# Hand-over from the mixer's output projection to the Strassen feed-forward: late-token norms, first weight loads, operand preparation, and pacing of the down projection

A Trainium2 kernel in Tile, reviewed for correctness before it was run.

## The reference

~~~python
import jax, jax.numpy as jnp
from jax import lax
import numpy as np
D_MODEL = 1024
BATCH = 1
SEQ = 1024
DEPTH = 1
N_META = 16
HEAD_DIM = 64
MIX_WIDTH = D_MODEL
W_A = MIX_WIDTH // 2
W_B = MIX_WIDTH - W_A
N_HEADS_A = W_A // HEAD_DIM
N_HEADS_B = W_B // HEAD_DIM
CONV_A_WIDTH = 3
CONV_B_WIDTH = 31
IN_PROJ_WIDTH = 3 * W_A + 2 * W_B
D_FF = ((8 * D_MODEL // 3 + 255) // 256) * 256
RMS_EPS = 1e-6
LN_EPS = 1e-5
kernel_name = "hybrid_shortconv_conformer_block"
def rms_norm(x, g):
    xf = x.astype(jnp.float32)
    y = xf * lax.rsqrt(jnp.mean(xf * xf, axis=-1, keepdims=True) + RMS_EPS)
    return (y * g.astype(jnp.float32)).astype(x.dtype)
def layer_norm(x, g, b):
    xf = x.astype(jnp.float32)
    mu = jnp.mean(xf, axis=-1, keepdims=True)
    var = jnp.mean(jnp.square(xf - mu), axis=-1, keepdims=True)
    y = (xf - mu) * lax.rsqrt(var + LN_EPS)
    return (y * g.astype(jnp.float32) + b.astype(jnp.float32)).astype(x.dtype)
def causal_depthwise_conv(u, w):
    k = w.shape[0]
    return lax.conv_general_dilated(
        u, w[:, None, :].astype(u.dtype),
        window_strides=(1,), padding=[(k - 1, 0)],
        dimension_numbers=("NWC", "WIO", "NWC"),
        feature_group_count=u.shape[-1])
def mixer(xn, w_in, conv_a_w, conv_b_w, conv_b_bias, ln_b_gain, ln_b_bias, w_out):
    h = jnp.einsum("btd,de->bte", xn, w_in)
    b_gate, c_gate, h_a, glu_val, glu_gate = jnp.split(
        h, [W_A, 2 * W_A, 3 * W_A, 3 * W_A + W_B], axis=-1)
    y_a = b_gate * causal_depthwise_conv(c_gate * h_a, conv_a_w)
    g = glu_val * jax.nn.sigmoid(glu_gate)
    z = causal_depthwise_conv(g, conv_b_w) + conv_b_bias.astype(g.dtype)
    y_b = jax.nn.silu(layer_norm(z, ln_b_gain, ln_b_bias))
    y = jnp.concatenate([y_a, y_b], axis=-1)
    return jnp.einsum("bte,ed->btd", y, w_out)
def swiglu(xn, w_gate, w_up, w_down):
    a = jnp.einsum("btd,df->btf", xn, w_gate)
    u = jnp.einsum("btd,df->btf", xn, w_up)
    return jnp.einsum("btf,fd->btd", jax.nn.silu(a) * u, w_down)
def setup_inputs(seed: int = 0) -> dict:
    key = jax.random.key(seed)
    ks = jax.random.split(key, 20)
    f32 = jnp.float32
    def nrm(k, shape, scale):
        return jax.random.normal(k, shape, f32) * scale
    def gain(k, n):
        return jnp.ones((DEPTH, n), f32) + 0.05 * jax.random.normal(k, (DEPTH, n), f32)
    return {
        "x": jax.random.normal(ks[0], (BATCH, SEQ, D_MODEL), f32),
        "meta_tokens": nrm(ks[1], (N_META, D_MODEL), 1.0),
        "pre_mix_norm": gain(ks[2], D_MODEL),
        "w_in": nrm(ks[3], (DEPTH, D_MODEL, IN_PROJ_WIDTH), D_MODEL ** -0.5),
        "conv_a_w": nrm(ks[4], (DEPTH, CONV_A_WIDTH, W_A), CONV_A_WIDTH ** -0.5),
        "conv_b_w": nrm(ks[5], (DEPTH, CONV_B_WIDTH, W_B), CONV_B_WIDTH ** -0.5),
        "conv_b_bias": nrm(ks[6], (DEPTH, W_B), 0.02),
        "ln_b_gain": gain(ks[7], W_B),
        "ln_b_bias": nrm(ks[8], (DEPTH, W_B), 0.02),
        "w_out": nrm(ks[9], (DEPTH, MIX_WIDTH, D_MODEL), MIX_WIDTH ** -0.5),
        "post_mix_norm": gain(ks[10], D_MODEL),
        "pre_ffn_norm": gain(ks[11], D_MODEL),
        "w_gate": nrm(ks[12], (DEPTH, D_MODEL, D_FF), D_MODEL ** -0.5),
        "w_up": nrm(ks[13], (DEPTH, D_MODEL, D_FF), D_MODEL ** -0.5),
        "w_down": nrm(ks[14], (DEPTH, D_FF, D_MODEL), D_FF ** -0.5),
        "post_ffn_norm": gain(ks[15], D_MODEL),
    }
def reference(x, meta_tokens, pre_mix_norm, w_in, conv_a_w, conv_b_w, conv_b_bias,
              ln_b_gain, ln_b_bias, w_out, post_mix_norm, pre_ffn_norm,
              w_gate, w_up, w_down, post_ffn_norm):
    b = x.shape[0]
    meta = jnp.broadcast_to(meta_tokens[None].astype(x.dtype), (b, N_META, x.shape[-1]))
    h = jnp.concatenate([meta, x], axis=1)
    for l in range(DEPTH):
        mix = mixer(rms_norm(h, pre_mix_norm[l]), w_in[l], conv_a_w[l], conv_b_w[l],
                    conv_b_bias[l], ln_b_gain[l], ln_b_bias[l], w_out[l])
        h = h + rms_norm(mix, post_mix_norm[l])
        ff = swiglu(rms_norm(h, pre_ffn_norm[l]), w_gate[l], w_up[l], w_down[l])
        h = h + rms_norm(ff, post_ffn_norm[l])
    return h[:, N_META:, :]
_drawn_inputs = setup_inputs
def setup_inputs(seed=0):
    import zlib
    import numpy as np
    out = dict(_drawn_inputs(seed))
    spreads = {}
    factors = {'conv_b_bias': 3.372, 'ln_b_bias': 6.503}
    for name, (base, spread) in spreads.items():
        noise = np.random.default_rng([zlib.crc32(name.encode()), seed]).standard_normal(out[name].shape)
        drawn = base * np.exp(spread * noise) if base else spread * noise
        out[name] = __import__('jax').numpy.asarray(drawn.astype(out[name].dtype))
    for name, factor in factors.items():
        out[name] = (out[name] * factor).astype(out[name].dtype)
    return out
~~~

## The kernel before

This version passed the check below.

~~~python
from contextlib import ExitStack
import concourse.bass as bass
import concourse.tile as tile
from concourse import mybir
from concourse.masks import make_identity
from concourse._compat import with_exitstack
F32 = mybir.dt.float32
F32R = mybir.dt.float32r
I32 = mybir.dt.int32
AF = mybir.ActivationFunctionType
ALU = mybir.AluOpType
PSUM = bass.MemoryType.PSUM
P = 128
D = 1024
SEQ = 1024
META = 16
PAD = 4
TT = PAD + META + SEQ
T3 = TT // 3
CA = 3
CB = 31
TC = SEQ + CA - 1
C3 = TC // 3
G0 = CB - 1 - META - PAD
DFF = 2816
KD = D // P
NF = DFF // P
NP = NF // 2
HALF = SEQ // 2
RMS_EPS = 1e-6
LN_EPS = 1e-5
MAGIC = 1597463007.0
RSCALE = -1.0 / 8192.0
LOW = 2000
HEAD = (1, 6, 7, 7)
O_MIX = 0
O_CA = O_MIX + KD
O_CB = O_CA + 4 * CA
O_CBB = O_CB + 4 * CB
O_LG = O_CBB + 4
O_LB = O_LG + 4
NPAR = O_LB + 4
@with_exitstack
def hybrid_block(ctx: ExitStack, tc: tile.TileContext, xT, x, w_in, w_out, w_gate, w_up, w_down, par, g_post, g_ffn, g_out, out):
    nc = tc.nc
    const = ctx.enter_context(tc.tile_pool(name="const", bufs=1))
    dram = ctx.enter_context(tc.tile_pool(name="dram", bufs=1, space=bass.MemoryType.DRAM))
    wp = ctx.enter_context(tc.tile_pool(name="wp", bufs=3))
    xg = ctx.enter_context(tc.tile_pool(name="xg", bufs=8))
    sm = ctx.enter_context(tc.tile_pool(name="sm", bufs=2))
    tp = ctx.enter_context(tc.tile_pool(name="tp", bufs=5))
    pa = ExitStack()
    aux = pa.enter_context(tc.tile_pool(name="aux", bufs=2, space=PSUM))
    ident = const.tile([P, P], F32, name="ident")
    make_identity(nc, ident)
    pw = aux.tile([P, 512], F32, tag="a", name="warm")
    for i in range(12):
        nc.tensor.matmul(pw[:, :P], ident, ident, start=True, stop=True)
    ones = const.tile([P, P], F32, name="ones")
    nc.vector.memset(ones, 1.0 / 512.0)
    pr = const.tile([P, NPAR], F32, name="pr")
    def big(name, dt=F32R, pool=None):
        return (pool or xg).tile([P, 2 * TT if pool is None else 4 * HALF], dt, tag="x", name=name)
    def blocks(t):
        return t[:, : 4 * HALF].rearrange("p (a b) -> p a b", a=4)
    def load_unit(src, name):
        ws = wp.tile([P, D], F32, tag="ws", name=f"ws_{name}", bufs=3)
        nc.sync.dma_start(ws, src)
        return ws
    def split_unit(ws, name, eng=None):
        wh = wp.tile([P, D], F32R, tag="wh", name=f"wh_{name}")
        wl = wp.tile([P, D], F32R, tag="wl", name=f"wl_{name}")
        nc.scalar.copy(wh, ws)
        (eng or nc.gpsimd).tensor_tensor(wl, ws, wh.bitcast(F32), op=ALU.subtract)
        return wh, wl
    def unit(src, name, eng=None):
        return split_unit(load_unit(src, name), name, eng)
    def mm3(o, lh, ll, rh, rl, start, stop, again=False):
        nc.tensor.matmul(o, lh, rh, start=start, stop=False, skip_group_check=again)
        nc.tensor.matmul(o, lh, rl, start=False, stop=False, skip_group_check=again)
        nc.tensor.matmul(o, ll, rh, start=False, stop=stop, skip_group_check=again)
    def rsqrt_n(ss, inv_n, eps, n, name, more=None):
        v = sm.tile([P, 16], F32, tag="v", name=f"v_{name}")
        b = sm.tile([P, 16], I32, tag="b", name=f"b_{name}")
        s = sm.tile([P, 16], F32, tag="s", name=f"s_{name}")
        t = sm.tile([P, 16], F32, tag="tt", name=f"t_{name}")
        v, b, s, t = v[:, :n], b[:, :n], s[:, :n], t[:, :n]
        nc.vector.tensor_scalar(v, ss, inv_n, eps, op0=ALU.mult, op1=ALU.add)
        if more is not None:
            nc.vector.tensor_scalar(v, more, inv_n, v, op0=ALU.mult, op1=ALU.add)
        nc.vector.tensor_scalar(b, v.bitcast(I32), 1, None, op0=ALU.logical_shift_right)
        nc.vector.tensor_scalar(s.bitcast(I32), b, -1.0, MAGIC, op0=ALU.mult, op1=ALU.add)
        for k in (3.0, 12.0, 768.0):
            if n == 1:
                nc.vector.tensor_scalar(t, s, v, s, op0=ALU.mult, op1=ALU.mult)
            else:
                nc.vector.tensor_tensor(t, s, s, op=ALU.mult)
                nc.vector.tensor_tensor(t, t, v, op=ALU.mult)
            nc.vector.scalar_tensor_tensor(s, t, k, s, op0=ALU.subtract, op1=ALU.mult)
        return s
    p1 = ExitStack()
    ya = ExitStack()
    yap = ya.enter_context(tc.tile_pool(name="yap", bufs=8, side="right"))
    gp = p1.enter_context(tc.tile_pool(name="gp", bufs=4))
    ct = p1.enter_context(tc.tile_pool(name="ct", bufs=2))
    ps1 = p1.enter_context(tc.tile_pool(name="ps1", bufs=2, space=PSUM))
    def units_in(m):
        return w_in[m]
    M_B, M_C, M_H, M_V, M_G = 0, 4, 8, 12, 16
    nc.scalar.dma_start(pr, par)
    xhb = [big(f"xh{j}").rearrange("p (a b) -> p a b", a=2) for j in range(4)]
    xlb = [big(f"xl{j}").rearrange("p (a b) -> p a b", a=2) for j in range(4)]
    for t in xhb + xlb:
        nc.gpsimd.memset(t[:, :, :PAD].bitcast(F32), 0.0)
    xh = [xhb[k // 2][:, k % 2, :] for k in range(KD)]
    xl = [xlb[k // 2][:, k % 2, :] for k in range(KD)]
    def load_x(k):
        t = tp.tile([P, TT], F32, tag="t", name=f"xs{k}")[:, PAD:]
        nc.sync.dma_start(t, xT[k])
        return t
    w0 = {}
    for n in ("g0", "v0"):
        w0[n] = [wp.tile([P, D], dt, tag=tag, name=f"{tag}_in_{n}", bufs=3) for dt, tag in ((F32, "ws"), (F32R, "wh"), (F32R, "wl"))]
    def load_w0(n, m, c):
        nc.sync.dma_start(w0[n][0][:, c], units_in(m)[:, c])
    def split_w0(n, c):
        ws, wh, wl = w0[n]
        nc.scalar.copy(wh[:, c], ws[:, c])
        nc.vector.tensor_tensor(wl[:, c], ws[:, c], wh[:, c].bitcast(F32), op=ALU.subtract)
    sa = [gp.tile([P, G0 + TT], F32, tag="g", name=f"sa{j}")[:, G0 + PAD :] for j in range(2)]
    def split_x(k):
        h, l, t = xh[k][:, PAD:], xl[k][:, PAD:], xs[k]
        g = pr[:, O_MIX + k : O_MIX + k + 1]
        nc.scalar.activation(h, t, AF.Copy, scale=g)
        nc.vector.scalar_tensor_tensor(l, t, g, h.bitcast(F32), op0=ALU.mult, op1=ALU.subtract)
    def square_x(k):
        t = xs[k]
        if k < 2:
            nc.scalar.activation(sa[k], t, AF.Square)
        else:
            nc.scalar.activation(t, t, AF.Square)
            j = int(k in (3, 5))
            (nc.vector, nc.gpsimd)[j].tensor_tensor(sa[j], sa[j], t, op=ALU.add)
    xs = {}
    cut = [slice(0, 2 * P), slice(2 * P, D)]
    for j in range(2):
        load_w0("g0", M_G, cut[j])
        xs[j] = load_x(j)
        load_w0("v0", M_V, cut[j])
    for k in range(2, KD):
        xs[k] = load_x(k)
    for j in range(2):
        split_w0("g0", cut[j])
        split_x(j)
        split_w0("v0", cut[j])
    for k in range(KD):
        if k >= 2:
            split_x(k)
        square_x(k)
    wg0, wv0 = w0["g0"][1:], w0["v0"][1:]
    pg0 = ps1.tile([P, 3, 512], F32, tag="p", name="p_g0")
    pv0 = ps1.tile([P, 3, 512], F32, tag="p", name="p_v0")
    def mm_k(p, w, k, t0, n, parts):
        ks = slice(k * P, (k + 1) * P)
        for j in range(parts):
            ts_ = slice(t0 + j * n, t0 + (j + 1) * n)
            mm3(p[:, j, :n], w[0][:, ks], w[1][:, ks], xh[k][:, ts_], xl[k][:, ts_], k == 0, k == KD - 1)
    for k in range(KD):
        mm_k(pg0, wg0, k, 0, T3, 3)
        mm_k(pv0, wv0, k, 0, T3, 3)
    NT = SEQ // P
    ss = aux.tile([P, 512], F32, tag="a", name="ss_x")
    nc.vector.tensor_tensor(sa[0], sa[0], sa[1], op=ALU.add)
    for i in range(NT + 1):
        c = slice(META + i * P, META + (i + 1) * P) if i < NT else slice(0, META)
        nc.tensor.matmul(ss[: c.stop - c.start, i : i + 1], sa[0][:, c], ones[:, :1], start=True, stop=True)
    sx = sm.tile([P, 16], F32, tag="sx", name="sx")
    nc.gpsimd.memset(sx, 1.0)
    nc.vector.tensor_copy(sx[:, :NT], ss[:, :NT])
    nc.vector.tensor_copy(sx[:META, NT : NT + 1], ss[:META, NT : NT + 1])
    rx = rsqrt_n(sx[:, : NT + 1], 512.0 / D, RMS_EPS, NT + 1, "x")
    rB = gp.tile([P, TT], F32, tag="rB", name="rB", bufs=1)
    nc.gpsimd.memset(rB[:, :PAD], 0.0)
    for i0, i1 in ((NT, NT + 1), (0, 4), (4, 8)):
        pb = aux.tile([P, 512], F32, tag="a", name=f"pb_x{i0}")
        for i in range(i0, i1):
            n = P if i < NT else META
            nc.tensor.transpose(pb[:, (i - i0) * P : (i - i0) * P + n], rx[:n, i : i + 1].broadcast_to([n, P]), ident[:n, :n])
        n = META if i0 == NT else 512
        o = PAD if i0 == NT else PAD + META + i0 * P
        nc.scalar.activation(rB[:, o : o + n], pb[:, :n], AF.Copy, scale=RSCALE)
    r2 = gp.tile([P, TT], F32, tag="r2", name="r2", bufs=1)
    nc.gpsimd.tensor_tensor(r2, rB, rB, op=ALU.mult)
    rB3 = rB.rearrange("p (a b) -> p a b", a=3)
    gpad = []
    def glu(a, pgt, pvt, first):
        sg = tp.tile([P, TT], F32, tag="t", name=f"sg{a}")
        sg3 = sg.rearrange("p (a b) -> p a b", a=3)
        if first:
            nc.scalar.copy(sg3, pgt[:, :, :T3])
            vs = tp.tile([P, TT], F32, tag="t", name=f"vs{a}")
            nc.scalar.copy(vs.rearrange("p (a b) -> p a b", a=3), pvt()[:, :, :T3])
            nc.vector.tensor_tensor(sg, sg, rB, op=ALU.mult)
        else:
            nc.vector.tensor_tensor(sg3, pgt[:, :, :T3], rB3, op=ALU.mult)
        nc.scalar.activation(sg, sg, AF.Sigmoid)
        nc.gpsimd.tensor_tensor(sg, sg, rB, op=ALU.mult)
        gt = gp.tile([P, G0 + TT], F32, tag="g", name=f"g{a}")
        nc.gpsimd.memset(gt[:, :G0], 0.0)
        if first:
            nc.vector.tensor_tensor(gt[:, G0:], vs, sg, op=ALU.mult)
        else:
            nc.vector.tensor_tensor(gt[:, G0:].rearrange("p (a b) -> p a b", a=3), pvt()[:, :, :T3], sg3, op=ALU.mult)
        gpad.append(gt)
    z = [gp.tile([P, SEQ], F32, tag="z", name=f"z{a}") for a in range(4)]
    wb = lambda a, j: pr[:, O_CB + a * CB + j : O_CB + a * CB + j + 1]
    def conv_head(a):
        nc.scalar.activation(z[a], gpad[a][:, 0:SEQ], AF.Identity, scale=wb(a, 0), bias=pr[:, O_CBB + a : O_CBB + a + 1])
        for j in range(1, HEAD[a]):
            t = ct.tile([P, SEQ], F32, tag="ct", name=f"ct{a}{j}")
            nc.scalar.activation(t, gpad[a][:, j : j + SEQ], AF.Copy, scale=wb(a, j))
            nc.gpsimd.tensor_tensor(z[a], z[a], t, op=ALU.add)
    def conv_tail(pieces, psum=True):
        if psum:
            acc = [aux.tile([P, 512], F32, tag="a", name=f"acc{a}{hf}") for a, hf in pieces]
        else:
            acc = [z[a][:, hf * HALF : (hf + 1) * HALF] for a, hf in pieces]
        first = min(HEAD[a] for a, hf in pieces)
        for j in range(first, CB):
            for (a, hf), p in zip(pieces, acc):
                if j < HEAD[a]:
                    continue
                o = z[a][:, hf * HALF : (hf + 1) * HALF]
                s = gpad[a][:, hf * HALF + j : hf * HALF + j + HALF]
                nc.vector.scalar_tensor_tensor(o if j == CB - 1 else p, s, wb(a, j), o if j == HEAD[a] else p, op0=ALU.mult, op1=ALU.add)
    yh, yl = [None] * 8, [None] * 8
    yb = {}
    def chunk_sum(t, src):
        nc.vector.tensor_tensor(t, src(0), src(1), op=ALU.add)
        nc.vector.tensor_tensor(t, t, src(2), op=ALU.add)
        nc.vector.tensor_tensor(t, t, src(3), op=ALU.add)
        return t
    def spread(col, name):
        pb = aux.tile([P, 512], F32, tag="a", name=f"pb_{name}")
        for i in range(4):
            nc.tensor.transpose(pb[:, i * P : (i + 1) * P], col[:, i : i + 1].broadcast_to([P, P]), ident)
        return pb
    def layer_norm(hf):
        hs = slice(hf * HALF, (hf + 1) * HALF)
        zs = chunk_sum(ct.tile([P, SEQ], F32, tag="ct", name=f"zs{hf}")[:, :HALF], lambda a: z[a][:, hs])
        pm = aux.tile([P, 512], F32, tag="a", name=f"pm{hf}")
        nc.tensor.matmul(pm, ones, zs, start=True, stop=True)
        sq = [ct.tile([P, SEQ], F32, tag="ct", name=f"sq{hf}{i}") for i in range(2)]
        for a in range(4):
            nc.vector.tensor_tensor(z[a][:, hs], z[a][:, hs], pm, op=ALU.subtract)
            nc.scalar.activation(sq[a // 2][:, (a % 2) * HALF : (a % 2 + 1) * HALF], z[a][:, hs], AF.Square)
        vs = chunk_sum(sq[0][:, :HALF], lambda a: sq[a // 2][:, (a % 2) * HALF : (a % 2 + 1) * HALF])
        pst = aux.tile([P, 512], F32, tag="a", name=f"pst{hf}")
        for i in range(4):
            nc.tensor.matmul(pst[:, i : i + 1], vs[:, i * P : (i + 1) * P], ones[:, :1], start=True, stop=True)
        var = sm.tile([P, 16], F32, tag="var", name=f"var{hf}")
        nc.vector.tensor_copy(var[:, :4], pst[:, :4])
        r = rsqrt_n(var[:, :4], 1.0, LN_EPS, 4, f"ln{hf}")
        pv = spread(r, f"r{hf}")
        for a in range(4):
            if yh[4 + a] is None:
                if a % 2 == 0:
                    for j in "hl":
                        yb[j] = big(f"yb{j}{a}")[:, : 2 * SEQ].rearrange("p (a b) -> p a b", a=2)
                yh[4 + a] = yb["h"][:, a % 2, :]
                yl[4 + a] = yb["l"][:, a % 2, :]
            zz = z[a][:, hs]
            nc.vector.scalar_tensor_tensor(zz, zz, RSCALE, pv, op0=ALU.mult, op1=ALU.mult)
            nc.scalar.activation(zz, zz, AF.Silu, scale=pr[:, O_LG + a : O_LG + a + 1], bias=pr[:, O_LB + a : O_LB + a + 1])
            nc.scalar.copy(yh[4 + a][:, hs], zz)
            nc.vector.tensor_tensor(yl[4 + a][:, hs], zz, yh[4 + a][:, hs].bitcast(F32), op=ALU.subtract)
    def later():
        return tc.high_priority(offset=-LOW)
    glu(0, pg0, lambda: pv0, True)
    with later():
        conv_head(0)
    def proj(m, name, t0, n, parts):
        w = unit(units_in(m), name)
        p = ps1.tile([P, 3, 512], F32, tag="p", name=f"p_{name}")
        for k in range(KD):
            mm_k(p, w, k, t0, n, parts)
        return p
    def background(a):
        with later():
            conv_head(a)
            if a == 1:
                conv_tail([(0, 0), (0, 1)])
            elif a == 2:
                conv_tail([(1, 0), (2, 0)])
            elif a == 3:
                conv_tail([(3, 0), (1, 1)])
    for a in range(1, 4):
        pgt = proj(M_G + a, f"in_g{a}", 0, T3, 3)
        glu(a, pgt, lambda: proj(M_V + a, f"in_v{a}", 0, T3, 3), False)
        background(a)
    T0 = PAD + META
    rC = r2[:, T0 - CA + 1 :]
    rS = rB[:, T0:]
    for a in range(4):
        pc = proj(M_C + a, f"in_c{a}", T0 - CA + 1, C3, 3)
        cs = tp.tile([P, TT], F32, tag="t", name=f"cs{a}")[:, :TC]
        cs3 = cs.rearrange("p (a b) -> p a b", a=3)
        nc.scalar.copy(cs3, pc[:, :, :C3])
        nc.gpsimd.tensor_tensor(cs, cs, rC, op=ALU.mult)
        ph = proj(M_H + a, f"in_h{a}", T0 - CA + 1, C3, 3)
        nc.vector.tensor_tensor(cs3, ph[:, :, :C3], cs3, op=ALU.mult)
        wa = lambda j: pr[:, O_CA + a * CA + j : O_CA + a * CA + j + 1]
        cv = tp.tile([P, TT], F32, tag="t", name=f"cv{a}")[:, :SEQ]
        nc.scalar.activation(cv, cs[:, 0:SEQ], AF.Copy, scale=wa(0))
        for j in range(1, CA):
            u = tp.tile([P, TT], F32, tag="t", name=f"u{a}{j}")[:, :SEQ]
            nc.scalar.activation(u, cs[:, j : j + SEQ], AF.Copy, scale=wa(j))
            nc.gpsimd.tensor_tensor(cv, cv, u, op=ALU.add)
        nc.gpsimd.tensor_tensor(cv, cv, rS, op=ALU.mult)
        pb = proj(M_B + a, f"in_b{a}", T0, HALF, 2)
        cv2 = cv.rearrange("p (a b) -> p a b", a=2)
        nc.vector.tensor_tensor(cv2, pb[:, 0:2, :], cv2, op=ALU.mult)
        h = yap.tile([P, SEQ], F32R, tag="y", name=f"yh{a}")
        l = yap.tile([P, SEQ], F32R, tag="y", name=f"yl{a}")
        nc.scalar.copy(h, cv)
        nc.vector.tensor_tensor(l, cv, h.bitcast(F32), op=ALU.subtract)
        yh[a], yl[a] = h, l
        if a == 1:
            layer_norm(0)
            with later():
                conv_tail([(2, 1), (3, 1)], psum=False)
    gB = {}
    for name, src in (("post", g_post), ("ffn", g_ffn)):
        t = tp.tile([P, TT], F32, tag="t", name=f"gB_{name}")[:, :D]
        nc.scalar.dma_start(t, src.broadcast_to([P, D]))
        nc.scalar.mul(t, t, RSCALE)
        gB[name] = t
    layer_norm(1)
    p1.close()
    bp = ctx.enter_context(tc.tile_pool(name="bp", bufs=2))
    p2 = ExitStack()
    hp = p2.enter_context(tc.tile_pool(name="hp", bufs=4))
    ps2 = pa.enter_context(tc.tile_pool(name="ps2", bufs=6, space=PSUM))
    jp = ya.enter_context(tc.tile_pool(name="jp", bufs=2))
    hd = [dram.tile([P, D], F32, tag=f"hd{i}", name=f"hd{i}") for i in range(KD)]
    def leave_psum(i, p):
        jk = jp.tile([P, D], F32, tag="jk", name=f"jk{i}")
        s1 = sm.tile([P, 16], F32, tag="s1", name=f"s1_{i}", bufs=3)
        for q in range(2):
            d = slice(q * 512, (q + 1) * 512)
            sq = jp.tile([P, 512], F32, tag="sq", name=f"sq{i}{q}")
            nc.scalar.activation(sq, p[q], AF.Square, accum_out=s1[:, q : q + 1])
            nc.vector.tensor_tensor(jk[:, d], p[q], gB["post"][:, d], op=ALU.mult)
        return jk, s1
    def post_mix(i, jk, s1):
        h = hp.tile([P, D], F32, tag="h", name=f"h{i}")
        nc.sync.dma_start(h, x[i * P : (i + 1) * P, :])
        r1 = rsqrt_n(s1[:, 0:1], 1.0 / D, RMS_EPS, 1, f"pm{i}", s1[:, 1:2])
        nc.vector.scalar_tensor_tensor(h, jk, r1, h, op0=ALU.mult, op1=ALU.add)
        nc.sync.dma_start(hd[i], h)
        return h
    raw = {}
    def ffn_norm(i, h):
        n = tp.tile([P, TT], F32, tag="t", name=f"hn{i}")[:, :D]
        s2 = sm.tile([P, 16], F32, tag="s2", name=f"s2_{i}")
        nc.scalar.activation(n, h, AF.Square, accum_out=s2[:, 0:1])
        r2 = rsqrt_n(s2[:, 0:1], 1.0 / D, RMS_EPS, 1, f"pf{i}")
        nc.vector.scalar_tensor_tensor(n, h, r2, gB["ffn"], op0=ALU.mult, op1=ALU.mult)
        return n
    def turn(i, n):
        c = slice((i % 4) * P, (i % 4 + 1) * P)
        for q in range(2):
            pt = aux.tile([P, 512], F32, tag="a", name=f"pt{i}_{q}")
            for k in range(4):
                nc.tensor.transpose(pt[:, k * P : (k + 1) * P], n[:, (4 * q + k) * P : (4 * q + k + 1) * P], ident)
            p4 = pt.rearrange("p (a b) -> p a b", a=4)
            nc.scalar.copy(raw[q, i // 4][:, :, c], p4)
            if (q, i // 4) == (0, 0):
                nc.vector.tensor_copy(B11[0][:, :, c], p4)
                nc.vector.tensor_tensor(B11[1][:, :, c], p4, B11[0][:, :, c].bitcast(F32), op=ALU.subtract)
    B11 = [blocks(big(f"B11{j}", pool=bp)) for j in "hl"]
    for q, t in ((0, 0), (1, 1), (0, 1), (1, 0)):
        raw[q, t] = blocks(big(f"raw{q}{t}", F32))
    for grp in ((0, 1, 2), (3, 4, 5), (6, 7)):
        pm = {i: [ps2.tile([P, 512], F32, tag="p", name=f"po{i}{q}") for q in range(2)] for i in grp}
        for k in range(KD):
            w = unit(w_out[k], f"o{grp[0]}_{k}")
            for i in grp:
                c = slice(i * P, (i + 1) * P)
                for q in range(2):
                    d = slice(q * 512, (q + 1) * 512)
                    mm3(pm[i][q], yh[k][:, c], yl[k][:, c], w[0][:, d], w[1][:, d], k == 0, k == KD - 1)
        left = {i: leave_psum(i, pm[i]) for i in grp}
        if grp[-1] < KD - 1:
            for i in grp:
                turn(i, ffn_norm(i, post_mix(i, *left[i])))
    order_ = ExitStack()
    order_.enter_context(tc.manual_schedule())
    late = {i: post_mix(i, *left[i]) for i in grp}
    late = {i: ffn_norm(i, late[i]) for i in grp}
    ya.close()
    p2.close()
    rp = ctx.enter_context(tc.tile_pool(name="rp", bufs=5, side="right", reuse_waits="tile"))
    st = ctx.enter_context(tc.tile_pool(name="st", bufs=13, reuse_waits="tile"))
    psf = None
    def bank(name):
        return (psf or ps2).tile([P, 512], F32, tag="p", name=name)
    def piece(name):
        return st.tile([P, 512], F32, tag="s", name=name)
    def add(o, a, b, eng=None):
        (eng or nc.vector).tensor_tensor(o, a, b, op=ALU.add)
    def sub(o, a, b, eng=None):
        (eng or nc.vector).tensor_tensor(o, a, b, op=ALU.subtract)
    def mul(o, a, b, eng=None):
        (eng or nc.vector).tensor_tensor(o, a, b, op=ALU.mult)
    n_ops = [0]
    def operand(src, name):
        t = wp.tile([P, 2, 512], F32R, tag=("wh", "wl")[n_ops[0] % 2], name=f"op_{name}")
        n_ops[0] += 1
        nc.scalar.copy(t[:, 0, :], src)
        sub(t[:, 1, :], src, t[:, 0, :].bitcast(F32))
        return t
    def split_big(src, name, pools):
        o = [blocks(big(f"{name}{j}", pool=p)) for j, p in zip("hl", pools)]
        for h in range(2):
            s = slice(2 * h, 2 * h + 2)
            nc.scalar.copy(o[0][:, s, :], src[:, s, :])
            sub(o[1][:, s, :], src[:, s, :], o[0][:, s, :].bitcast(F32))
        return o
    def halves(f, o, a, b):
        for h in range(2):
            s = slice(2 * h, 2 * h + 2)
            f(o[:, s, :], a[:, s, :], b[:, s, :])
    names = ("A11", "A12", "A22", "S1", "S2", "S3", "S4")
    gd = {n: [dram.tile([P, 512], F32, tag=f"gd{n}_{j}", name=f"gd{n}_{j}") for j in range(NP)] for n in names}
    class Pair:
        def __init__(self, j):
            self.j, self.w, self.pb, self.v = j, [], {}, {}
            for m, src in enumerate((w_gate, w_up)):
                u = []
                for i in range(2):
                    if (m + i) % 2:
                        t = tp.tile([P, TT], F32, tag="t", name=f"u{j}{m}{i}")[:, :D]
                    else:
                        t = wp.tile([P, D], F32, tag="ws", name=f"u{j}{m}{i}")
                    nc.sync.dma_start(t, src[i * NP + j])
                    u.append(t)
                self.w.append((u[0][:, :512], u[0][:, 512:], u[1][:, :512], u[1][:, 512:]))
        def a_side(self, n, m):
            a11, a12, a21, a22 = self.w[m]
            if n == 1:
                s = a11
            elif n == 6:
                s1 = self.v["S1", m] = piece(f"S1{self.j}{m}")
                add(s1, a21, a22)
                sub(a21, a11, a21)
                sub(a11, s1, a11)
                s = a11
            elif n == 2:
                s = a12
            elif n == 5:
                s = self.v["S1", m]
            elif n == 7:
                s = a21
            elif n == 3:
                sub(a12, a12, a11)
                s = a12
            else:
                s = a22
            return operand(s, f"{n}_{self.j}{m}")
        def product(self, n, ops):
            where = {1: "x1", 2: "x1", 6: "y1", 5: "y2", 7: "x2", 4: "x2", 3: "y3"}[n]
            for m in range(2):
                if n not in (2, 4):
                    self.pb[where, m] = bank(f"{where}{self.j}{m}")
                p = self.pb[where, m]
                for k in range(4):
                    ks = slice(k * P, (k + 1) * P)
                    mm3(p, ops[m][:, 0, ks], ops[m][:, 1, ks], X[n][0][:, k, :], X[n][1][:, k, :], n not in (2, 4) and k == 0, k == 3, n in (2, 4))
            return lambda: [self.leave(n, m, self.pb[where, m]) for m in range(2)]
        def leave(self, n, m, p):
            v, j = self.v, self.j
            if n == 1:
                v["U2", m] = piece(f"U2{j}{m}")
                nc.scalar.copy(v["U2", m], p)
            elif n == 6:
                add(v["U2", m], p, v["U2", m])
            elif n == 2:
                if m == 0:
                    v["G11"] = piece(f"G11{j}")
                    nc.scalar.activation(v["G11"], p, AF.Silu)
                else:
                    mul(v["G11"], p, v["G11"])
                    self.store("A11", v["G11"])
            elif n == 5:
                v["U4", m] = piece(f"U4{j}{m}")
                add(v["U4", m], p, v["U2", m])
            elif n == 7:
                v["C22", m] = piece(f"C22{j}{m}")
                add(v["C22", m], p, v["U4", m])
                self.glu("C22", m)
            elif n == 3:
                add(v["U4", m], p, v["U4", m])
                self.glu("U4", m)
            else:
                add(v["U2", m], p, v["U2", m])
                self.glu("U2", m)
                if m == 1:
                    self.sums()
        def glu(self, c, m):
            v = self.v
            if m == 0:
                nc.scalar.activation(v[c, 0], v[c, 0], AF.Silu)
            else:
                mul(v[c, 0], v[c, 0], v[c, 1], nc.gpsimd)
        def store(self, name, t):
            nc.sync.dma_start(gd[name][self.j], t)
        def sums(self):
            v = self.v
            g11, g12, g21, g22 = v["G11"], v["U2", 0], v["U4", 0], v["C22", 0]
            self.store("A12", g12)
            self.store("A22", g22)
            s1 = piece(f"GS1{self.j}")
            add(s1, g21, g22, nc.gpsimd)
            self.store("S1", s1)
            sub(g21, g11, g21, nc.gpsimd)
            self.store("S3", g21)
            s2 = piece(f"GS2{self.j}")
            sub(s2, s1, g11, nc.gpsimd)
            self.store("S2", s2)
            s4 = piece(f"GS4{self.j}")
            sub(s4, g12, s2, nc.gpsimd)
            self.store("S4", s4)
    X = {1: B11}
    r11, r21, r12, r22 = raw[0, 0], raw[1, 0], raw[0, 1], raw[1, 1]
    def prepare():
        halves(sub, r11, r12, r11)
        X[5] = split_big(r11, "T1", (None, None))
        halves(sub, r11, r22, r11)
        X[6] = split_big(r11, "T2", (rp, rp))
        X[3] = split_big(r22, "B22", (rp, rp))
        halves(sub, r12, r22, r12)
        halves(sub, r21, r21, r11)
        X[7] = split_big(r12, "T3", (None, None))
        X[4] = split_big(r21, "T4", (None, rp))
    pairs = {0: Pair(0), 1: Pair(1)}
    order = [(j, n) for n in (1, 2) for j in range(2)] + [(j, n) for j in range(2) for n in (6, 5, 7, 3, 4)]
    order += [(j, n) for j in range(2, NP) for n in (1, 6, 2, 5, 7, 3, 4)]
    def a_side(s):
        if s >= len(order):
            return
        j, n = order[s]
        if n == 1 and 2 <= j + 1 < NP and j:
            pairs[j + 1] = Pair(j + 1)
        made[s] = [pairs[j].a_side(n, m) for m in range(2)]
    made = {}
    LEAD = 2
    last = None
    for s in range(LEAD):
        a_side(s)
    for s, (j, n) in enumerate(order):
        if s == 2:
            pa.close()
            psf = ctx.enter_context(tc.tile_pool(name="psf", bufs=8, space=PSUM, reuse_waits="tile"))
        done = pairs[j].product(n, made.pop(s))
        if s < 2:
            turn(6 + s, late[6 + s])
            if s == 0:
                X[2] = split_big(r21, "B21", (None, None))
            else:
                prepare()
        if last:
            last()
        a_side(s + LEAD)
        last = done
    gO = tp.tile([P, TT], F32, tag="t", name="gB_out")[:, :D]
    nc.scalar.dma_start(gO, g_out.broadcast_to([P, D]))
    nc.scalar.mul(gO, gO, RSCALE)
    hold = {n: blocks(big(n, F32, p)) for n, p in (("E1", rp), ("E5", rp), ("D11", None), ("D22", None))}
    E1, E5, D11, D22 = (hold[n] for n in ("E1", "E5", "D11", "D22"))
    QX = [bank(f"qx{i}") for i in range(4)]
    QY = [bank(f"qy{i}") for i in range(4)]
    ssq = [[sm.tile([P, 16], F32, tag="sp", name=f"sp{t}{dh}", bufs=4) for dh in range(2)] for t in range(2)]
    def squares(i, dh, src):
        jk = piece(f"jo{i}{dh}")
        nc.scalar.activation(jk, src, AF.Square, accum_out=ssq[i // 4][dh][:, i % 4 : i % 4 + 1])
    hr = {}
    def residual(ti):
        hr[ti] = tp.tile([P, TT], F32, tag="t", name=f"hr{ti}")[:, :D]
        nc.sync.dma_start(hr[ti], hd[ti])
    def scale(ti, r, parts, q):
        y, dq = parts[q], slice(q * 512, (q + 1) * 512)
        if q == 1:
            nc.scalar.activation(y, y, AF.Copy, scale=r)
            add(y, y, hr[ti][:, dq], nc.gpsimd)
        else:
            nc.vector.scalar_tensor_tensor(y, y, r, hr[ti][:, dq], op0=ALU.mult, op1=ALU.add)
        return lambda eng: eng.dma_start(out[ti * P : (ti + 1) * P, dq], y)
    work, made, loads = [], {}, {}
    def down(n, an, bside, banks, begin, leave):
        for j in range(NP - 2):
            work.append([n, j, an, bside, [(banks[i], i, j, begin and j == 0, False, not begin, None) for i in range(4)]])
        work.append([n, NP - 2, an, bside, []])
        work.append([n, NP - 1, an, bside, [(banks[i], i, j, False, j == NP - 1, not begin, leave) for i in range(4) for j in (NP - 2, NP - 1)]])
    def load(s):
        if s < len(work):
            n, j, an = work[s][:3]
            if s < 3:
                loads[s] = wp.tile([P, D], F32, tag="ws", name=f"a{n}_{j}")[:, :512]
            elif s < 6:
                loads[s] = tp.tile([P, TT], F32, tag="t", name=f"a{n}_{j}")[:, :512]
            else:
                loads[s] = piece(f"a{n}_{j}")
            nc.sync.dma_start(loads[s], gd[an][j])
    ready = {}
    def bsum(s):
        if s < len(work):
            ready[s] = work[s][3](work[s][1])
    def sides(s):
        bsum(s + 1)
        if s < len(work):
            n, j, an = work[s][:3]
            made[n, j] = operand(loads.pop(s), f"da{n}_{j}"), operand(ready.pop(s), f"db{n}_{j}")
    AHEAD = 6
    def run():
        bsum(0)
        for s in range(LEAD):
            sides(s)
        last()
        todo = []
        for s, (n, _, _, _, mms) in enumerate(work):
            for bank_, i, j, b, e, again, leave in mms:
                c = slice(i * P, (i + 1) * P)
                oa, ob = made[n, j]
                mm3(bank_, oa[:, 0, c], oa[:, 1, c], ob[:, 0, :], ob[:, 1, :], b, e, again)
                if e:
                    todo.append(lambda f=leave, i=i, b=bank_: f(i, b))
            load(s + AHEAD)
            sides(s + LEAD)
            if n == 3 and s % NP == 0:
                for ti in range(4):
                    residual(ti)
            if mms and not mms[-1][4]:
                for f in todo[:4]:
                    f()
                todo = todo[4:] + after
                after.clear()
        order_.close()
        for f in todo:
            f()
    after = []
    g0, g1 = gO[:, :512], gO[:, 512:]
    def in_place(f, o, a, b):
        def made(j):
            f(wd[j][o], wd[j][a], wd[j][b])
            return wd[j][o]
        return made
    def leave5(i, p):
        nc.scalar.copy(E5[:, i, :], p)
    def leave1(i, p):
        nc.scalar.copy(E1[:, i, :], p)
    def leave2(i, p):
        squares(i, 0, p)
        mul(D11[:, i, :], p, g0)
    def leave6(i, p):
        add(E1[:, i, :], p, E1[:, i, :])
        sub(E5[:, i, :], E1[:, i, :], E5[:, i, :], nc.gpsimd)
    def leave7(i, p):
        t = D22[:, i, :]
        add(t, p, E1[:, i, :])
        squares(4 + i, 1, t)
        mul(t, t, g1, nc.gpsimd)
    def finish3():
        tot = sm.tile([P, 16], F32, tag="tot", name="tot0")
        add(tot[:, :4], ssq[0][0][:, :4], ssq[0][1][:, :4])
        r = rsqrt_n(tot[:, :4], 1.0 / D, RMS_EPS, 4, "out0")
        def one(ti):
            parts = (D11[:, ti, :], E1[:, ti, :])
            st_ = [scale(ti, r[:, ti : ti + 1], parts, q) for q in range(2)]
            after.append(lambda: [f(nc.sync) for f in st_] + [residual(4 + ti)])
        return [lambda ti=ti: one(ti) for ti in range(4)]
    def leave3(i, p):
        t = E1[:, i, :]
        add(t, p, t)
        squares(i, 1, t)
        mul(t, t, g1, nc.gpsimd)
        if i == 3:
            after.append(lambda: after.extend(finish3()))
    def leave4(i, p):
        t = E5[:, i, :]
        add(t, p, t)
        squares(4 + i, 0, t)
        mul(t, t, g0, nc.gpsimd if i < 2 else nc.vector)
        a, b = (ssq[1][dh][:, i : i + 1] for dh in range(2))
        r = rsqrt_n(a, 1.0 / D, RMS_EPS, 1, f"out{4 + i}", b)
        for q in range(2):
            scale(4 + i, r, (t, D22[:, i, :]), q)(nc.sync)
    down(1, "A11", lambda j: wd[j][0], QX, True, leave1)
    down(5, "S1", in_place(sub, 0, 1, 0), QY, True, leave5)
    down(2, "A12", lambda j: wd[j][2], QX, False, leave2)
    down(6, "S2", in_place(sub, 0, 3, 0), QY, False, leave6)
    down(7, "S3", in_place(sub, 1, 3, 1), QX, True, leave7)
    down(3, "S4", lambda j: wd[j][3], QY, True, leave3)
    down(4, "A22", in_place(sub, 2, 2, 0), QX, False, leave4)
    wd = []
    for j in range(NP):
        t = big(f"wd{j}", F32, {0: bp, 1: bp, 2: rp, 3: rp, 10: rp}.get(j))[:, : 2 * D].rearrange("p (a b) -> p a b", a=4)
        nc.sync.dma_start(t, w_down[j].rearrange("p a (b c) -> p (a b) c", b=2))
        wd.append([t[:, i, :] for i in range(4)])
        if j in (1, 3, 5):
            load(j - 1)
            load(j)
    run()
_OUT = (1, SEQ, D)
def kernel(**inputs):
    import numpy as np
    import concourse.bacc as bacc
    from concourse.bass_utils import run_bass_kernel_spmd
    a = {k: np.asarray(v) for k, v in inputs.items()}
    def cols(v, n):
        v = v.reshape(-1, n, P)
        return np.transpose(v, (2, 1, 0)).reshape(P, -1)
    x = a["x"][0]
    tokens = np.concatenate([a["meta_tokens"], x], axis=0)
    par = np.concatenate(
        [
            cols(a["pre_mix_norm"], KD),
            cols(a["conv_a_w"][0], 4),
            cols(a["conv_b_w"][0], 4),
            cols(a["conv_b_bias"], 4),
            cols(a["ln_b_gain"], 4),
            cols(a["ln_b_bias"], 4),
        ],
        axis=1,
    )
    def units(w, n):
        return w.reshape(KD, P, n, P).transpose(2, 1, 0, 3).reshape(n, P, D)
    arrays = {
        "xT": np.ascontiguousarray(tokens.T).reshape(KD, P, META + SEQ),
        "x_tok": x,
        "w_in_u": units(a["w_in"][0], 20),
        "w_out_u": a["w_out"][0].reshape(KD, P, D),
        "w_gate_u": units(a["w_gate"][0], NF),
        "w_up_u": units(a["w_up"][0], NF),
        "w_down_u": a["w_down"][0].reshape(2, NP, P, D).transpose(1, 2, 0, 3),
        "par": par,
        "g_post": a["post_mix_norm"],
        "g_ffn": a["pre_ffn_norm"],
        "g_out": a["post_ffn_norm"],
    }
    arrays = {k: np.ascontiguousarray(v) for k, v in arrays.items()}
    nc = bacc.Bacc("TRN2", target_bir_lowering=False, num_devices=1)
    args = [nc.dram_tensor(k, v.shape, mybir.dt.from_np(v.dtype), kind="ExternalInput").ap() for k, v in arrays.items()]
    args.append(nc.dram_tensor("out", (SEQ, D), F32, kind="ExternalOutput").ap())
    with tile.TileContext(nc, schedule_with_timeline_sim=True) as tc:
        hybrid_block(tc, *args)
    r = run_bass_kernel_spmd(nc, [arrays], core_ids=[0])
    return r.results[0]["out"].reshape(_OUT)
~~~

## The change

The change shortens the stall between the output projection and the first feed-forward products. Most weight units of pairs 0 and 1 are requested before the last two token tiles are normalised; `pairs[1].load(1)` comes after. Those two tiles share one batched pair of reciprocal square roots in `norm_two`, and the Strassen right-hand sums are spread over the first product steps instead of one `prepare()` block. In the down projection it evacuates banks two at a time, holds three slices of the last product, and moves some elementwise work to GpSimd.

~~~diff
--- before.py
+++ after.py
@@ -366,8 +366,28 @@
         nc.scalar.activation(n, h, AF.Square, accum_out=s2[:, 0:1])
         r2 = rsqrt_n(s2[:, 0:1], 1.0 / D, RMS_EPS, 1, f"pf{i}")
         nc.vector.scalar_tensor_tensor(n, h, r2, gB["ffn"], op0=ALU.mult, op1=ALU.mult)
         return n
+    def residual_x(i):
+        h = hp.tile([P, D], F32, tag="h", name=f"h{i}")
+        nc.sync.dma_start(h, x[i * P : (i + 1) * P, :])
+        return h
+    def norm_two(grp, left, hs):
+        v = sm.tile([P, 16], F32, tag="s2", name="late1")
+        for q, i in enumerate(grp):
+            nc.vector.tensor_tensor(v[:, q : q + 1], left[i][1][:, 0:1], left[i][1][:, 1:2], op=ALU.add)
+        r = rsqrt_n(v[:, :2], 1.0 / D, RMS_EPS, 2, "pml")
+        v2 = sm.tile([P, 16], F32, tag="s2", name="late2")
+        n = {}
+        for q, i in enumerate(grp):
+            nc.vector.scalar_tensor_tensor(hs[i], left[i][0], r[:, q : q + 1], hs[i], op0=ALU.mult, op1=ALU.add)
+            n[i] = tp.tile([P, TT], F32, tag="t", name=f"hn{i}")[:, :D]
+            nc.scalar.activation(n[i], hs[i], AF.Square, accum_out=v2[:, q : q + 1])
+            nc.sync.dma_start(hd[i], hs[i])
+        r = rsqrt_n(v2[:, :2], 1.0 / D, RMS_EPS, 2, "pfl")
+        for q, i in enumerate(grp):
+            nc.vector.scalar_tensor_tensor(n[i], hs[i], r[:, q : q + 1], gB["ffn"], op0=ALU.mult, op1=ALU.mult)
+        return n
     def turn(i, n):
         c = slice((i % 4) * P, (i % 4 + 1) * P)
         for q in range(2):
             pt = aux.tile([P, 512], F32, tag="a", name=f"pt{i}_{q}")
@@ -393,17 +413,9 @@
         left = {i: leave_psum(i, pm[i]) for i in grp}
         if grp[-1] < KD - 1:
             for i in grp:
                 turn(i, ffn_norm(i, post_mix(i, *left[i])))
-    order_ = ExitStack()
-    order_.enter_context(tc.manual_schedule())
-    late = {i: post_mix(i, *left[i]) for i in grp}
-    late = {i: ffn_norm(i, late[i]) for i in grp}
-    ya.close()
-    p2.close()
-    rp = ctx.enter_context(tc.tile_pool(name="rp", bufs=5, side="right", reuse_waits="tile"))
-    st = ctx.enter_context(tc.tile_pool(name="st", bufs=13, reuse_waits="tile"))
-    psf = None
+    st = psf = None
     def bank(name):
         return (psf or ps2).tile([P, 512], F32, tag="p", name=name)
     def piece(name):
         return st.tile([P, 512], F32, tag="s", name=name)
@@ -434,21 +446,25 @@
     names = ("A11", "A12", "A22", "S1", "S2", "S3", "S4")
     gd = {n: [dram.tile([P, 512], F32, tag=f"gd{n}_{j}", name=f"gd{n}_{j}") for j in range(NP)] for n in names}
     class Pair:
         def __init__(self, j):
-            self.j, self.w, self.pb, self.v = j, [], {}, {}
+            self.j, self.u, self.pb, self.v = j, {}, {}, {}
+            if j >= 2:
+                for i in range(2):
+                    self.load(i)
+        def load(self, i):
+            j = self.j
             for m, src in enumerate((w_gate, w_up)):
-                u = []
-                for i in range(2):
-                    if (m + i) % 2:
-                        t = tp.tile([P, TT], F32, tag="t", name=f"u{j}{m}{i}")[:, :D]
-                    else:
-                        t = wp.tile([P, D], F32, tag="ws", name=f"u{j}{m}{i}")
-                    nc.sync.dma_start(t, src[i * NP + j])
-                    u.append(t)
-                self.w.append((u[0][:, :512], u[0][:, 512:], u[1][:, :512], u[1][:, 512:]))
+                if (m + i + (j < 2)) % 2:
+                    t = tp.tile([P, TT], F32, tag="t", name=f"u{j}{m}{i}")[:, :D]
+                else:
+                    t = wp.tile([P, D], F32, tag="ws", name=f"u{j}{m}{i}")
+                nc.sync.dma_start(t, src[i * NP + j])
+                self.u[m, i] = t
         def a_side(self, n, m):
-            a11, a12, a21, a22 = self.w[m]
+            a11, a12 = self.u[m, 0][:, :512], self.u[m, 0][:, 512:]
+            if n not in (1, 2):
+                a21, a22 = self.u[m, 1][:, :512], self.u[m, 1][:, 512:]
             if n == 1:
                 s = a11
             elif n == 6:
                 s1 = self.v["S1", m] = piece(f"S1{self.j}{m}")
@@ -532,21 +548,25 @@
             sub(s4, g12, s2, nc.gpsimd)
             self.store("S4", s4)
     X = {1: B11}
     r11, r21, r12, r22 = raw[0, 0], raw[1, 0], raw[0, 1], raw[1, 1]
-    def prepare():
-        halves(sub, r11, r12, r11)
-        X[5] = split_big(r11, "T1", (None, None))
-        halves(sub, r11, r22, r11)
-        X[6] = split_big(r11, "T2", (rp, rp))
-        X[3] = split_big(r22, "B22", (rp, rp))
-        halves(sub, r12, r22, r12)
-        halves(sub, r21, r21, r11)
-        X[7] = split_big(r12, "T3", (None, None))
-        X[4] = split_big(r21, "T4", (None, rp))
-    pairs = {0: Pair(0), 1: Pair(1)}
+    def tsums(i):
+        c = slice(i * P, (i + 1) * P)
+        sub(r11[:, :, c], r12[:, :, c], r11[:, :, c])
+        sub(T2r[:, :, c], r22[:, :, c], r11[:, :, c])
+    def split_lo(o, src):
+        for h in range(2):
+            s = slice(2 * h, 2 * h + 2)
+            sub(o[1][:, s, :], src[:, s, :], o[0][:, s, :].bitcast(F32))
+    def pair(name, pools):
+        return [blocks(big(f"{name}{j}", pool=p)) for j, p in zip("hl", pools)]
+    def copy_hi(o, src):
+        for h in range(2):
+            s = slice(2 * h, 2 * h + 2)
+            nc.scalar.copy(o[0][:, s, :], src[:, s, :])
     order = [(j, n) for n in (1, 2) for j in range(2)] + [(j, n) for j in range(2) for n in (6, 5, 7, 3, 4)]
     order += [(j, n) for j in range(2, NP) for n in (1, 6, 2, 5, 7, 3, 4)]
+    pairs = {}
     def a_side(s):
         if s >= len(order):
             return
         j, n = order[s]
@@ -554,24 +574,67 @@
             pairs[j + 1] = Pair(j + 1)
         made[s] = [pairs[j].a_side(n, m) for m in range(2)]
     made = {}
     LEAD = 2
+    order_ = ExitStack()
+    order_.enter_context(tc.manual_schedule())
+    late_h = {i: residual_x(i) for i in grp}
+    pairs = {0: Pair(0), 1: Pair(1)}
+    pairs[0].load(0)
+    pairs[1].load(0)
+    pairs[0].load(1)
+    a_side(0)
+    late = norm_two(grp, left, late_h)
+    pairs[1].load(1)
+    ya.close()
+    p2.close()
+    rp = ctx.enter_context(tc.tile_pool(name="rp", bufs=5, side="right", reuse_waits="tile"))
+    st = ctx.enter_context(tc.tile_pool(name="st", bufs=13, reuse_waits="tile"))
+    psf = None
+    X[2] = pair("B21", (None, None))
+    copy_hi(X[2], r21)
+    for h in range(2):
+        sub(X[2][1][:, 2 * h : 2 * h + 2, :], r21[:, 2 * h : 2 * h + 2, :], X[2][0][:, 2 * h : 2 * h + 2, :].bitcast(F32), nc.gpsimd)
+    T2r = blocks(big("T2r", F32))
+    a_side(1)
+    tsums(0)
+    tsums(1)
     last = None
-    for s in range(LEAD):
-        a_side(s)
+    def t2():
+        X[6] = pair("T2", (rp, rp))
+        copy_hi(X[6], T2r)
+        split_lo(X[6], T2r)
+    def t1():
+        X[5] = pair("T1", (None, rp))
+        copy_hi(X[5], r11)
+        split_lo(X[5], r11)
+    def t3():
+        halves(sub, r12, r22, r12)
+        X[7] = pair("T3", (rp, rp))
+        copy_hi(X[7], r12)
+        split_lo(X[7], r12)
+    def b22():
+        X[3] = pair("B22", (None, None))
+        copy_hi(X[3], r22)
+        split_lo(X[3], r22)
+    def t4():
+        halves(sub, r21, r21, T2r)
+        X[4] = pair("T4", (None, None))
+        copy_hi(X[4], r21)
+        split_lo(X[4], r21)
+    extra = {1: t2, 2: t1, 3: t3, 4: b22, 5: t4}
     for s, (j, n) in enumerate(order):
         if s == 2:
             pa.close()
             psf = ctx.enter_context(tc.tile_pool(name="psf", bufs=8, space=PSUM, reuse_waits="tile"))
         done = pairs[j].product(n, made.pop(s))
         if s < 2:
             turn(6 + s, late[6 + s])
-            if s == 0:
-                X[2] = split_big(r21, "B21", (None, None))
-            else:
-                prepare()
+            tsums(2 + s)
         if last:
             last()
+        if s in extra:
+            extra[s]()
         a_side(s + LEAD)
         last = done
     gO = tp.tile([P, TT], F32, tag="t", name="gB_out")[:, :D]
     nc.scalar.dma_start(gO, g_out.broadcast_to([P, D]))
@@ -587,22 +650,23 @@
     hr = {}
     def residual(ti):
         hr[ti] = tp.tile([P, TT], F32, tag="t", name=f"hr{ti}")[:, :D]
         nc.sync.dma_start(hr[ti], hd[ti])
-    def scale(ti, r, parts, q):
+    def scale(ti, r, parts, q, both=False):
         y, dq = parts[q], slice(q * 512, (q + 1) * 512)
-        if q == 1:
+        if q == 1 and not both:
             nc.scalar.activation(y, y, AF.Copy, scale=r)
             add(y, y, hr[ti][:, dq], nc.gpsimd)
         else:
             nc.vector.scalar_tensor_tensor(y, y, r, hr[ti][:, dq], op0=ALU.mult, op1=ALU.add)
         return lambda eng: eng.dma_start(out[ti * P : (ti + 1) * P, dq], y)
     work, made, loads = [], {}, {}
-    def down(n, an, bside, banks, begin, leave):
-        for j in range(NP - 2):
+    def down(n, an, bside, banks, begin, leave, held=2):
+        for j in range(NP - held):
             work.append([n, j, an, bside, [(banks[i], i, j, begin and j == 0, False, not begin, None) for i in range(4)]])
-        work.append([n, NP - 2, an, bside, []])
-        work.append([n, NP - 1, an, bside, [(banks[i], i, j, False, j == NP - 1, not begin, leave) for i in range(4) for j in (NP - 2, NP - 1)]])
+        for j in range(NP - held, NP - 1):
+            work.append([n, j, an, bside, []])
+        work.append([n, NP - 1, an, bside, [(banks[i], i, j, False, j == NP - 1, not begin, leave) for i in range(4) for j in range(NP - held, NP)]])
     def load(s):
         if s < len(work):
             n, j, an = work[s][:3]
             if s < 3:
@@ -640,11 +704,11 @@
             if n == 3 and s % NP == 0:
                 for ti in range(4):
                     residual(ti)
             if mms and not mms[-1][4]:
-                for f in todo[:4]:
+                for f in todo[:2]:
                     f()
-                todo = todo[4:] + after
+                todo = todo[2:] + after
                 after.clear()
         order_.close()
         for f in todo:
             f()
@@ -689,20 +753,20 @@
     def leave4(i, p):
         t = E5[:, i, :]
         add(t, p, t)
         squares(4 + i, 0, t)
-        mul(t, t, g0, nc.gpsimd if i < 2 else nc.vector)
+        mul(t, t, g0, nc.gpsimd)
         a, b = (ssq[1][dh][:, i : i + 1] for dh in range(2))
         r = rsqrt_n(a, 1.0 / D, RMS_EPS, 1, f"out{4 + i}", b)
         for q in range(2):
-            scale(4 + i, r, (t, D22[:, i, :]), q)(nc.sync)
+            scale(4 + i, r, (t, D22[:, i, :]), q, i == 3)(nc.sync)
     down(1, "A11", lambda j: wd[j][0], QX, True, leave1)
     down(5, "S1", in_place(sub, 0, 1, 0), QY, True, leave5)
     down(2, "A12", lambda j: wd[j][2], QX, False, leave2)
     down(6, "S2", in_place(sub, 0, 3, 0), QY, False, leave6)
     down(7, "S3", in_place(sub, 1, 3, 1), QX, True, leave7)
     down(3, "S4", lambda j: wd[j][3], QY, True, leave3)
-    down(4, "A22", in_place(sub, 2, 2, 0), QX, False, leave4)
+    down(4, "A22", in_place(lambda o, a, b: sub(o, a, b, nc.gpsimd), 2, 2, 0), QX, False, leave4, 3)
     wd = []
     for j in range(NP):
         t = big(f"wd{j}", F32, {0: bp, 1: bp, 2: rp, 3: rp, 10: rp}.get(j))[:, : 2 * D].rearrange("p (a b) -> p a b", a=4)
         nc.sync.dma_start(t, w_down[j].rearrange("p a (b c) -> p (a b) c", b=2))
~~~

## The check

The check is the build for the chip, then a run in the instruction-level simulator with its race detector on. The run must end, and the outputs must be finite and agree with the reference within bounds. The ways it can end:

A. it passes
B. a data race: two accesses to the same memory (SBUF, PSUM or DRAM) that nothing orders, a PSUM bank conflict among them
C. a semaphore race: a wait that different increments can meet, or an increment or clear that is not ordered with a wait and can change what the wait sees
D. deadlock or hang: instructions wait on each other for ever, whether the build finds the cycle, the simulator stops, or the run times out
E. NaN or inf turns up in an output or on the way
F. wrong values: finite, but they differ from the reference by more than the check allows
G. a read of memory that was never written or still holds another tile's data, or an access out of bounds
H. the build refuses the kernel: no space, an operand or instruction that the hardware rules do not allow, or a check of the builder such as low-precision accumulation
I. the chip stops the program with an error

## The review, before the run

**Least trusted place: tag "t" of `tp` around `norm_two`.** The pool has `bufs=5`. From `order_.enter_context(tc.manual_schedule())` on, each engine keeps code order, and tiles of one tag get slots in the order the code first writes them.

Entering the section:
- `gB_post` is finished after the last `leave_psum`.
- `hn3` to `hn5` are finished after `turn`.
- `gB_ffn` is live, because `norm_two` still reads it.

The loads use `if (m + i + (j < 2)) % 2` to pick `tp`:
- `pairs[0].load(0)`: `u000` in `tp`, `u010` in `ws`.
- `pairs[1].load(0)`: `u100` in `tp`, `u110` in `ws`.
- `pairs[0].load(1)`: `u011` in `tp`, `u001` in `ws`.

So `gB_ffn`, `u000`, `u100` and `u011` hold four slots. `hn6` takes the fifth at its Square activation. `hn7` needs a sixth.

Which of the five can be released without `hn7`?
- `gB_ffn`: its last reader is `scalar_tensor_tensor(n[i], hs[i], r..., gB["ffn"])` for tile 7. That writes `hn7` and reads an `r` computed from both columns of `v2`.
- `hn6`: its final write needs the same `r`, so it needs `hn7`'s `accum_out`. `turn(6)` comes after that.
- `u000`: read again for products 2, 6 and 3.
- `u100`: read by `a_side(1)` and later products of pair 1.
- `u011`: read for products 6, 7 and 4.

The `operand` copies for those later products are on ScalarE, behind `hn7`'s activation. Every release therefore waits on `hn7`, and `hn7` waits on a release. That is a closed cycle.

The old order wrote `hn6` and `hn7` before any pair load. `gB_ffn` then freed itself, and `hn6` was freed by PE transposes that needed nothing blocked. Batching both norms also removed the chance to finish tile 6 first.

**Tag "ws", three slots.** `u010`, `u110` and `u001` fill it. `u101` waits for `u010`, whose last use is pair 0's product 3. Pair 1 first needs `u101` at its product 6, which is later. The old code also had a fourth `ws` load waiting. SP stores queue behind it, but no cycle was found.

**xg and rp slots.** `yb` frees four xg slots for `B21` (2), `T2r` and `T1h`. `B22` takes those of `r11` and `r12`; `T4` takes those of `r22` and `T2r`. `rp` holds `T2` (2), `T1l` and `T3` (2), which is 5 of 5. Safe.

**Operand readiness.** `extra` builds X6, X5, X7, X3, X4 at steps 1 to 5. They are first used at steps 4, 5, 6, 7 and 8. Safe.

**Strassen sums.** `tsums(0)` and `tsums(1)` read right-hand token blocks 4 and 5, already turned. `tsums(2)` and `tsums(3)` follow `turn(6)` and `turn(7)`. T1, T2, T3 and T4 have the old formulas. B11 was copied separately before `r11` is overwritten.

**Norm numerics.** The `n == 2` path of `rsqrt_n` computes the same iteration. RSCALE is still in `gB`. The columns of `late1` and `late2` are written before use.

**Down projection.** Holding three slices needs three `wh` and three `wl` operands, exactly the slots available. Nothing follows product 4. Evacuating two closures per trip clears each bank well before its next group. `finish3` and the stores also drain within the eight issuing trips of product 4.

**PSUM.** `turn(6)` and `turn(7)` still precede `pa.close()` at step 2. Tile orders the bank accesses.

Chances: A 9%, B 1%, C 1%, D 84%, E 1%, F 1%, G 1%, H 2%, I 0%.

Forecast: D

## The result

The version deadlocked.

~~~text
DeadlockException: Deadlock detected!
Tile hn7_3276 (needed by I-3277, InstActivation from kernel.py::384) is waiting for a slot of tag 't' of pool 'tp' (bufs=5); all of that tag's slots are held by gB_ffn_2157, hn6_3272, u000_3233, u011_3243, u100_3237.
Tile u101_3297 (needed by I-3298, InstDMACopy from kernel.py::461) is waiting for a slot of tag 'ws' of pool 'wp' (bufs=3); all of that tag's slots are held by u001_3241, u010_3235, u110_3239.
If the tiles on a line above must be live at the same time, raise bufs= for their tag or give some of them another tag.
  line 819, in kernel: with tile.TileContext(nc, schedule_with_timeline_sim=True) as tc:
~~~

## The repair

A later version passed the same check. Against the failing version:

~~~diff
--- before.py
+++ after.py
@@ -454,7 +454,7 @@
         def load(self, i):
             j = self.j
             for m, src in enumerate((w_gate, w_up)):
-                if (m + i + (j < 2)) % 2:
+                if (m + i) % 2 if j >= 2 else i == 1 or (m, j) == (0, 0):
                     t = tp.tile([P, TT], F32, tag="t", name=f"u{j}{m}{i}")[:, :D]
                 else:
                     t = wp.tile([P, D], F32, tag="ws", name=f"u{j}{m}{i}")
@@ -570,7 +570,7 @@
         if s >= len(order):
             return
         j, n = order[s]
-        if n == 1 and 2 <= j + 1 < NP and j:
+        if j + 1 < NP and (n == 1 and j >= 2 or n == 6 and j == 1):
             pairs[j + 1] = Pair(j + 1)
         made[s] = [pairs[j].a_side(n, m) for m in range(2)]
     made = {}
@@ -581,10 +581,10 @@
     pairs = {0: Pair(0), 1: Pair(1)}
     pairs[0].load(0)
     pairs[1].load(0)
-    pairs[0].load(1)
     a_side(0)
     late = norm_two(grp, left, late_h)
-    pairs[1].load(1)
+    pairs[0].load(1)
+    del late_h, left
     ya.close()
     p2.close()
     rp = ctx.enter_context(tc.tile_pool(name="rp", bufs=5, side="right", reuse_waits="tile"))
@@ -628,10 +628,12 @@
             psf = ctx.enter_context(tc.tile_pool(name="psf", bufs=8, space=PSUM, reuse_waits="tile"))
         done = pairs[j].product(n, made.pop(s))
         if s < 2:
-            turn(6 + s, late[6 + s])
+            turn(6 + s, late.pop(6 + s))
             tsums(2 + s)
         if last:
             last()
+        if s == 2:
+            pairs[1].load(1)
         if s in extra:
             extra[s]()
         a_side(s + LEAD)
~~~

## Which parts matter

Each of these was run through the same check:

- the repair without its part at lines 457 to 457 (from `if (m + i + (j < 2)) % 2:`) of the failing version: passed the check
- the repair without its part at lines 631 to 631 (from `turn(6 + s, late[6 + s])`) of the failing version: passed the check
- the repair without its part at lines 573 to 573 (from `if n == 1 and 2 <= j + 1 < NP and j:`) of the failing version: deadlocked ("DeadlockException: Deadlock detected! / Tile u211_3319 (needed by I-3320, InstDMACopy from kernel.py::461) is waiting for a slot of tag 'ws' of pool 'wp' (bufs=3); all of that tag's slots are held by u100_3237, u110_3239, u200_3313. / If the tiles on a line above must be live at the same time, raise bufs= for their tag or give some of them another tag.")
- only the part of the repair at lines 457 to 457 (from `if (m + i + (j < 2)) % 2:`) of the failing version: deadlocked, as before
- only the part of the repair at lines 573 to 573 (from `if n == 1 and 2 <= j + 1 < NP and j:`) of the failing version: deadlocked, as before
- only the part of the repair at lines 631 to 631 (from `turn(6 + s, late[6 + s])`) of the failing version: deadlocked, as before

## Why

The fault is an over-subscribed slot tag: `tp`, tag "t", with `bufs=5`. The lines that cause it are `pairs[0].load(1)` standing before `late = norm_two(grp, left, late_h)`, and the batching inside `norm_two`. All of them lie under `manual_schedule()`, so each engine keeps code order.

The first writes to tag "t" run in this order. `gB_ffn` is written earlier and is still live. `pairs[0].load(0)` puts `u000` there, `pairs[1].load(0)` puts `u100` there, and `pairs[0].load(1)` puts `u011` there, all by `if (m + i + (j < 2)) % 2`. In the first trip of `norm_two`'s second loop, the Square activation gives `hn6` the fifth slot. In the second trip the same activation, the one the message names, needs a sixth for `hn7`. The message lists exactly those five holders.

Each holder's last use comes after the waiter in code order.
- `hn6` and `gB_ffn` end only after the `r` named `"pfl"`. That `r` reads both columns of `v2`, and the second column is written by the waiting activation.
- `u000`, `u100` and `u011` are read by later `a_side` calls, whose `nc.scalar.copy` stands behind that activation on ScalarE.

So `hn7` waits for five holders, and every one of them waits for `hn7`. The earlier version wrote `hn6` and `hn7` before any pair load.

The `u101` line of the message is best read as downstream. `u101` comes after `hn7` in code and wants a "ws" slot held by `u001`, `u010` and `u110`, which later `a_side` calls release. Those calls are stuck behind `hn7`.

In the repair, `pairs[0].load(1)` moves below `norm_two`. Before `hn7` the tag then holds `gB_ffn`, `u000` and `hn6`, because the new rule at line 457 also sends `u100` to "ws", so `hn7` takes the fourth slot. Under the old rule `u100` is there too, and `hn7` takes the fifth. This breaks the cycle itself and does not merely quiet the report. The move was not run alone.

The new rule at line 457 is not needed, since the repair without it passed. Alone it still deadlocked. By count, with the load still early, `gB_ffn`, `u000`, `u001`, `u011` and `hn6` would fill the tag. `late.pop` at line 631 is not needed either: the repair without it passed, and alone it deadlocked as before.

Line 573 is needed, but for a different cycle that the repair's other moves would open. `order[1]` is `(1, 1)`, so under the old condition `a_side(1)` builds `Pair(2)`. Its loads then precede `pairs[1].load(1)`, which has moved to `if s == 2:`.

In the run without line 573, `u211` waits on "ws", held by `u100`, `u110` and `u200`. `u100` and `u110` are last read for pair 1's product 3, entry 12 of `order`. That comes after pair 1's product 6, entry 9, which needs `u101` and `u111`. Those loads stand behind `u211` on the sync queue. The new condition builds `Pair(2)` at entry 9, in trip 7, after the load in trip 2.

Three things are not settled: whether moving `pairs[0].load(1)` alone would pass, whether moving `pairs[1].load(1)` to trip 2 was necessary, and whether `del late_h, left` does anything. None was run singly.

## On a chip

The exception is raised while the kernel is built, so no program reaches a chip. The wait is a true cycle in the code's own order and not an artefact of the checker. The Trainium skill's "Debugging Trainium Hangs" names an unsatisfiable set of dependencies or semaphore waits as a cause of kernel hangs, so such waits would be expected to hang if they were emitted; this was not run.

## The review in hindsight

The review was right in letter and in mechanism. The deciding step was to list the live tiles of tag "t" in first-write order and conclude "`hn7` needs a sixth". It then asked of each of the five holders whether it could be released without `hn7`. The message names the same waiter and the same five holders.

It also treated the "ws" wait as no cycle of its own, which agrees with the code's order but was not tested alone: "`u101` waits for `u010`, whose last use is pair 0's product 3", with "no cycle was found". The message lists `u101` too, but its holders are released only by work that stands behind `hn7`.

The areas it called safe, such as the `xg` and `rp` counts, the `extra` steps and the three held slices, are unchanged in the later version that passed. The review did not mention that `a_side(1)` builds `Pair(2)`. That was not the fault in this version, but it became one once the repair moved pair 1's second load.

## What to carry to other kernels

When loads are hoisted above other work under a fixed schedule, list the tiles of each shared tag in first-write order and compare the live count with `bufs`. For each holder, ask whether its last use stands behind the waiter, on the same engine or through data. Batching two items through one shared reduction keeps the first item live until the second has run, so it can raise the count by one. When a load is moved later to free a slot, check which other loads now stand ahead of it on the same queue, as the run without line 573 shows.
